# A change to a kernel

A Trainium2 kernel in Tile. Each change is traced through the code before it is run; then its result is given, and at the end why.

## The inputs

From the reference program:

~~~python
D_MODEL = 2048
BATCH = 1
SEQ = 512
DEPTH = 1
CHUNK = 64
HEAD_DIM = 128
N_HEADS_SB = 8
N_HEADS_FOX = 8
W_SB = N_HEADS_SB * HEAD_DIM
W_FOX = N_HEADS_FOX * HEAD_DIM
MIX_WIDTH = W_SB + W_FOX
IN_COLS = 3 * W_SB + 3 * W_FOX + N_HEADS_FOX
D_FF = 4 * D_MODEL
Q_BLOCK = 128
EPS = 1e-6
kernel_name = "hybrid_stickbreaking_fox_block"
_drawn_inputs = setup_inputs
def setup_inputs(seed: int = 0) -> dict:
    key = jax.random.key(seed)
    ks = jax.random.split(key, 12)
    f32 = jnp.float32
    x = jax.random.normal(ks[0], (BATCH, SEQ, D_MODEL), f32)
    g_attn = 1.0 + 0.05 * jax.random.normal(ks[1], (DEPTH, D_MODEL), f32)
    w_in = jax.random.normal(ks[2], (DEPTH, D_MODEL, IN_COLS), f32) * D_MODEL ** -0.5
    b_f = jax.random.uniform(ks[3], (DEPTH, N_HEADS_FOX), f32, 1.0, 4.0)
    g_out_sb = 1.0 + 0.05 * jax.random.normal(ks[4], (DEPTH, W_SB), f32)
    g_out_fox = 1.0 + 0.05 * jax.random.normal(ks[5], (DEPTH, W_FOX), f32)
    w_out = jax.random.normal(ks[6], (DEPTH, MIX_WIDTH, D_MODEL), f32) * MIX_WIDTH ** -0.5
    g_mlp = 1.0 + 0.05 * jax.random.normal(ks[7], (DEPTH, D_MODEL), f32)
    w_up = jax.random.normal(ks[8], (DEPTH, D_MODEL, D_FF), f32) * D_MODEL ** -0.5
    w_down = jax.random.normal(ks[9], (DEPTH, D_FF, D_MODEL), f32) * D_FF ** -0.5
    g_final = 1.0 + 0.05 * jax.random.normal(ks[10], (D_MODEL,), f32)
    return {"x": x, "g_attn": g_attn, "w_in": w_in, "b_f": b_f,
            "g_out_sb": g_out_sb, "g_out_fox": g_out_fox, "w_out": w_out,
            "g_mlp": g_mlp, "w_up": w_up, "w_down": w_down, "g_final": g_final}
def setup_inputs(seed=0):
    import zlib
    import numpy as np
    out = dict(_drawn_inputs(seed))
    spreads = {}
    factors = {}
    for name, (base, spread) in spreads.items():
        noise = np.random.default_rng([zlib.crc32(name.encode()), seed]).standard_normal(out[name].shape)
        drawn = base * np.exp(spread * noise) if base else spread * noise
        out[name] = __import__('jax').numpy.asarray(drawn.astype(out[name].dtype))
    for name, factor in factors.items():
        out[name] = (out[name] * factor).astype(out[name].dtype)
    return out
~~~

## The kernel

This version passes the check below. Parts that the changes do not touch are left out, as marked.

~~~python
from contextlib import ExitStack
import concourse.bass as bass
import concourse.tile as tile
from concourse import mybir
from concourse._compat import with_exitstack
from concourse.masks import make_identity
F32 = mybir.dt.float32
F32R = mybir.dt.float32r
AF = mybir.ActivationFunctionType
ALU = mybir.AluOpType
PSUM = bass.MemoryType.PSUM
P = 128
NT = 512
TB = NT // P
D = 2048
KC = D // P
NH = 8
DFF = 4 * D
EPS = 1e-6
SCALE = P ** -0.5
NEG = -1.0e30
WSB = NH * P
O1 = 6 * WSB
NU = DFF // P // 2
OFF_Q = [896, 1024, 512, 0]
OFF_T = [0, 512, 1024, 896]
@with_exitstack
def block_kernel(ctx, tc, x, g_attn, w_in, b_f, g_out_sb, g_out_fox, w_out, g_mlp, w_up, w_down, g_final, y):
    nc = tc.nc
    pe, act, dve, pool, sp = nc.tensor, nc.scalar, nc.vector, nc.gpsimd, nc.sync
    x = x[0]
    y = y[0]
    w_in, w_out, w_up, w_down = w_in[0], w_out[0], w_up[0], w_down[0]
    cp = ctx.enter_context(tc.tile_pool(name="const", bufs=1))
    wp = ctx.enter_context(tc.tile_pool(name="w", bufs=3))
    cp.tile([P, 96], F32, name="pad0")
    pad = ctx.enter_context(tc.tile_pool(name="pad", bufs=1, side="right"))
    pad.tile([P, 120], F32, name="pad2")
    up_cm = tc.tile_pool(name="u", bufs=1, side="right")
    up = up_cm.__enter__()
    dp = ctx.enter_context(tc.tile_pool(name="dp", bufs=1, space=bass.MemoryType.DRAM))
    acc_cm = tc.tile_pool(name="acc", bufs=4, space=PSUM)
    acc = acc_cm.__enter__()
    lows = [None]
    def split(hi, lo, src, scale=None):
        if scale is None:
            ins = act.copy(hi, src)
            lows[0] = dve.tensor_tensor(lo, src, hi.bitcast(F32), op=ALU.subtract)
        else:
            ins = act.mul(hi, src, scale)
            dve.scalar_tensor_tensor(lo, src, scale, hi.bitcast(F32), op0=ALU.mult, op1=ALU.subtract)
        return ins
    more_parts, turn = [], [0]
    def hi_lo(n):
        turn[0] += 1
        i = turn[0] % (3 + len(more_parts))
        if i >= 3:
            return [w[:, :n] for w in more_parts[i - 3]()]
        return [wp.tile([P, 2 * NT], F32R, tag=f"w{c}", name=f"w{c}")[:, :n] for c in "hl"]
    def load_w(src, a, b):
        raw = wp.tile([P, a, b], F32, tag="wraw", name="wraw")
        src = src if isinstance(src, list) else [src]
        for i, r in enumerate(src):
            n = b // len(src)
            sp.dma_start(raw[:, :, i * n:(i + 1) * n], r)
        out = []
        per = min(a, 2 * NT // b)
        for i in range(0, a, per):
            hi, lo = (w.rearrange("p (a b) -> p a b", a=per) for w in hi_lo(per * b))
            split(hi, lo, raw[:, i:i + per, :])
            out += [(hi[:, j, :], lo[:, j, :]) for j in range(per)]
        return out
    def mm3(out, sh, sl, mh, ml, first, last):
        pe.matmul(out, sh, mh, start=first, stop=False, skip_group_check=True)
        pe.matmul(out, sh, ml, start=False, stop=False, skip_group_check=True)
        pe.matmul(out, sl, mh, start=False, stop=last, skip_group_check=True)
    def rsqrt(out, v, a, b):
        act.activation(a, v, AF.Ln)
        act.activation(a, a, AF.Exp, scale=-0.5)
        dve.scalar_tensor_tensor(b, a, -0.5, v, op0=ALU.mult, op1=ALU.mult)
        dve.tensor_tensor(b, b, a, op=ALU.mult)
        dve.scalar_tensor_tensor(out, b, 1.5, a, op0=ALU.add, op1=ALU.mult)
    def row_rstd(ss, name):
        v = cp.tile([P, TB], F32, name=name + "v")
        dve.tensor_reduce(v, ss, axis=mybir.AxisListType.X, op=ALU.add)
        dve.tensor_scalar(v, v, 1.0 / D, EPS, op0=ALU.mult, op1=ALU.add)
        a = cp.tile([P, TB], F32, name=name + "a")
        b = cp.tile([P, TB], F32, name=name + "b")
        rsqrt(v, v, a, b)
        return v
    def along_free(trp, r, wide):
        for t in range(TB):
            dve.tensor_copy(wide[:, t * P:(t + 1) * P], r[:, t:t + 1].to_broadcast([P, P]))
        ps = trp.tile([P, NT], F32, tag="tr", name="trb")
        for t in range(TB):
            pe.transpose(ps[:, t * P:(t + 1) * P], wide[:, t * P:(t + 1) * P], ident)
        return ps
    def u_tile(c):
        return tuple(up.tile([P, NT], F32R, tag=f"u{p}{c}", name=f"u{p}") for p in "hl")
    ident = cp.tile([P, P], F32, name="ident")
    make_identity(nc, ident)
    g_rows = cp.tile([KC, P], F32, name="g_rows")
    act.dma_start(g_rows, g_attn[0].rearrange("(h p) -> h p", p=P))
    act.preload_act_table_set("natural_log_exp_and_others")
    g_in = cp.tile([P, KC], F32, name="g_in")
    g_rest = cp.tile([P, KC + 2 * NH], F32, name="g_rest")
    g_up, g_sb, g_fx = g_rest[:, :KC], g_rest[:, KC:KC + NH], g_rest[:, KC + NH:]
    bf = cp.tile([P, NH], F32, name="bf")
    cp.tile([P, 16], F32, name="pad1")
    sums = cp.tile([P, TB, 4], F32, name="ss1")
    ss1, last_sum, before_last = sums[:, :, :2], sums[:, 0, 2:3], sums[:, 1, 2:3]
    ss2 = cp.tile([P, TB, 4], F32, name="ss2")
    ss3 = cp.tile([P, TB, 4], F32, name="ss3")
    mixp_cm = tc.tile_pool(name="mix", bufs=1, side="right")
    mixp = mixp_cm.__enter__()
    mixed = mixp.tile([P, 2 * NH, NT], F32, name="mixed")
    with (
        tc.tile_pool(name="hp", bufs=1) as hp,
        tc.tile_pool(name="att", bufs=1, side="right") as at,
    ):
        utri = at.tile([P, P], F32R, name="utri")
        onesr = at.tile([P, P], F32R, name="onesr")
        hH = hp.tile([P, KC, NT], F32R, name="hH")
        hL = hp.tile([P, KC, NT], F32R, name="hL")
        xq = x.rearrange("(t p) c -> p t c", p=P)
        def transpose_x(k, trp):
            c, i = divmod(k, 4)
            ps = trp.tile([P, NT], F32, tag="tr", name="tr")
            for t in range(TB):
                pe.transpose(ps[:, t * P:(t + 1) * P], mixed[:, 4 * c + t, i * P:(i + 1) * P], ident)
            return split(hH[:, k, :], hL[:, k, :], ps, g_in[:, k:k + 1])
        def accumulate_v(c0, m, steps, prepare=None, more=None):
            per = NT // m
            banks = [acc.tile([P, NT], F32, tag="acc", name="accv") for _ in range(2 if more is not None else TB // per)]
            if more is not None:
                banks += [more.tile([P, NT], F32, tag="more", name="accm") for _ in range(2)]
            ps = [banks[t // per][:, t % per * m:(t % per + 1) * m] for t in range(TB)]
            k1 = 0
            for step in steps:
                k0, k1 = k1, k1 + step
                if prepare is not None:
                    prepare(k0, step)
                w = load_w([w_in[k0 * P:(k0 + step) * P, c:c + m // len(c0)].rearrange("(a p) c -> p a c", p=P) for c in c0],
                           step, m)
                for t in range(TB):
                    ts = slice(t * P, (t + 1) * P)
                    for i in range(step):
                        k = k0 + i
                        mm3(ps[t], hH[:, k, ts], hL[:, k, ts], *w[i], k == 0 and t % per == 0, k == KC - 1)
            return ps
        def take_v(ps, pairs=1):
            vs = [tuple(at.tile([P, TB, 2 * P], F32R, tag=f"v{c}", name=f"v{c}", bufs=3) for c in "hl") for _ in range(pairs)]
            for t in range(TB):
                for i, (vh, vl) in enumerate(vs):
                    split(vh[:, t, :], vl[:, t, :], ps[t][:, i * 2 * P:(i + 1) * 2 * P], r1[:, t:t + 1])
            return vs
        def project_q(c0, c, rb):
            ps = acc.tile([P, NT], F32, tag="acc", name="accq")
            step = 8
            for k0 in range(0, KC, step):
                w = load_w(w_in[k0 * P:(k0 + step) * P, c0:c0 + P].rearrange("(a p) c -> p a c", p=P), step, P)
                for i in range(step):
                    k = k0 + i
                    mm3(ps, *w[i], hH[:, k, :], hL[:, k, :], k == 0, k == KC - 1)
            f = at.tile([P, NT], F32, tag="uh4", name="qf")
# ... lines 166 to 169 left out
        def wide(name, dt=F32):
            return at.tile([P, 1280], dt, tag=name, name=name)
        def scores(q, k):
            s = atp.tile([P, 1536], F32, tag="s", name="s")
            for i in (3, 2, 0, 1):
                n = (i + 1) * P
                qs = slice(i * P, (i + 1) * P)
                mm3(s[:, OFF_Q[i]:OFF_Q[i] + n], q[0][:, qs], q[1][:, qs], k[0][:, :n], k[1][:, :n], i != 0, True)
            return s[:, :1280]
        def rows(w):
            return [w[:, OFF_Q[i]:OFF_Q[i] + (i + 1) * P] for i in range(TB)]
        def causal(w, op, fill):
            for d, n in ((w[:, P:1280].rearrange("p (a b) -> p a b", b=384)[:, :, 256:], 3), (w[:, 896:1024], 1)):
                pool.affine_select(out=d, in_=d, compare_op=op, fill=fill, base=0,
                                   pattern=[[0, n], [-1, P]] if n > 1 else [[-1, P]], channel_multiplier=1)
        def weigh(h, v, hc, w, gv, left=2):
            pt = atp.tile([P, 1536], F32, tag="s", name="pt")
# ... lines 187 to 193 left out
            if left == 0:
                oq = atp.tile([P, 1536], F32, tag="s", name="oq")
                o, q = oq[:, :NT], oq[:, NT:2 * NT]
            else:
                o, q = atp.tile([P, NT], F32, tag="o", name="o"), None
# ... lines 199 to 202 left out
            if left == 0:
                os_, ra = (at.tile([P, NT], F32, name=f"{c}_last") for c in ("os", "ra"))
            else:
                os_ = at.tile([P, NT], F32, tag="ul4", name="os")
                ra = at.tile([P, NT], F32, tag="uh5", name="ra")
            if left == 1:
                n1 = at.tile([P, 2 * NT], F32, tag="vh", name="n1", bufs=3)
                n2 = at.tile([P, 2 * NT], F32R, tag="vl", name="n2", bufs=3)
# ... lines 211 to 217 left out
            if q is None:
                q = atp.tile([P, NT], F32, tag="o", name="ssq")
# ... lines 220 to 238 left out
        def attend_fox(h, v, hc, q, k):
            ck = atp.tile([P, NT], F32, tag="o", name="ck")
            pe.matmul(ck, nsel[:, h, :], ckT, start=True, stop=True)
            cb = at.tile([P, NT], F32, tag="ul5", name="cb")
# ... lines 243 to 248 left out
            ml = at.tile([P, P], F32, tag="ml", name="ml")
# ... lines 250 to 260 left out
        order = [NH + h for h in (6, 7, 0, 1, 2, 3, 4, 5)] + list(range(NH))
        def v_columns(h):
            return 2 * WSB + h * P if h < NH else o0 + 2 * WSB + (h - NH) * P
        with tc.tile_pool(name="tr0", bufs=2, space=PSUM) as trp:
            def columns(out, v, n):
                ps = trp.tile([P, NT], F32, tag="tr", name="trg")
                pe.transpose(ps[:, :n], v, ident[:n, :n])
                dve.tensor_copy(out, ps[:, :n])
            def column_vectors(out, *rows):
                n = sum(r.shape[0] for r in rows)
                v = at.tile([n, P], F32, tag="rows", name="rows")
                i = 0
                for r in rows:
                    act.dma_start(v[i:i + r.shape[0], :], r)
                    i += r.shape[0]
                columns(out, v, n)
            X_AT = {0: 1, 1: 1, 2: 2, 4: 2, 6: 2, 8: 4, 12: 4}
# ... lines 278 to 298 left out
            psr = along_free(trp, r1, at.tile([P, NT], F32, tag="uh4", name="rw"))
            rb = at.tile([P, NT], F32, name="rb")
            rbq = at.tile([P, NT], F32, name="rbq")
            act.copy(rb, psr)
            act.mul(rbq, psr, SCALE)
            s = at.tile([P, P], F32, tag="uh5", name="tri")
# ... lines 305 to 307 left out
            one = at.tile([P, P], F32, tag="ul5", name="one")
            pool.memset(one, 1.0)
            dve.tensor_copy(onesr, one)
            nsel = at.tile([P, NH, P], F32R, name="nsel")
# ... lines 312 to 317 left out
        with tc.tile_pool(name="attp", bufs=1, space=PSUM) as atp:
            fl = at.tile([P, TB, NH], F32, name="fl")
            chl = at.tile([P, TB, P], F32, name="chl")
            pool.memset(chl, 0.0)
            cr = at.tile([P, TB, NH], F32R, name="cr")
            cq = at.tile([P, TB, NH], F32, name="cq")
            lf = at.tile([P, TB, 2 * NH], F32R, name="lf")
            fe = at.tile([P, TB, NH], F32, name="fe")
# ... lines 326 to 333 left out
            cps = atp.tile([P, TB, 2 * NH], F32, tag="o", name="cps")
# ... lines 335 to 343 left out
            cT = atp.tile([P, NT], F32, tag="o", name="cT")
            for t in range(TB):
                pe.transpose(cT[:, t * P:(t + 1) * P], chl[:, t, :], ident)
            ckT = at.tile([P, NT], F32R, name="ckT")
            act.copy(ckT, cT)
            for n in range(0, 2 * NH, 2):
                def project(i):
                    h = order[n + i]
                    e = (o0 if h >= NH else 0) + h % NH * P
                    return project_q(e, 2 * i, rbq), project_q(e + WSB, 2 * i + 1, rb)
                def attend(i, qk):
                    h = order[n + i]
                    with tc.high_priority():
                        (attend_fox if h >= NH else attend_sb)(h % NH, v, i, *qk)
                qk = [project(0), project(1)]
                if n == 2 * NH - 2:
# ... lines 360 to 366 left out
    form = ctx.enter_context(tc.tile_pool(name="form", bufs=1, reuse_waits="tile"))
    F = {p: tuple(form.tile([P, KC // 2, 2 * P], F32R, tag=f"f{c}{p}", name=f"f{c}{p}") for c in "hl") for p in range(1, 8)}
    sm = ctx.enter_context(tc.tile_pool(name="sm", bufs=2, reuse_waits="tile"))
    xp_cm = tc.tile_pool(name="xp", bufs=1, reuse_waits="tile")
    xp = xp_cm.__enter__()
    trp_cm = tc.tile_pool(name="tr1", bufs=4, space=PSUM, reuse_waits="tile")
    trp = trp_cm.__enter__()
    xd = [dp.tile([P, TB, NT], F32, name=f"xd{n}") for n in range(4)]
    def a_form(p, c, out, s=None):
        a11, a21, a12, a22 = (c[:, :, i, j:j + 2 * P] for i in range(2) for j in (0, 2 * P))
        s = a22 if s is None else s
        if p == 5:
            dve.tensor_tensor(s, a21, a22, op=ALU.add)
        if p == 6:
            dve.tensor_tensor(s, s, a11, op=ALU.subtract)
        if p == 7:
            dve.tensor_tensor(a21, a11, a21, op=ALU.subtract)
        if p == 3:
            dve.tensor_tensor(a12, a12, s, op=ALU.subtract)
        split(*out, {1: a11, 2: a12, 5: s, 6: s, 4: a22, 7: a21, 3: a12}[p])
    A_ORDER = (1, 4, 5, 6, 2, 7, 3)
    for n in range(4):
        ns = slice(n * NT, (n + 1) * NT)
        ps = [acc.tile([P, NT], F32, tag="acc", name="acco") for _ in range(TB)]
        x2 = xp.tile([P, TB, NT], F32, tag="x2", name="x2")
        for k0 in range(0, 2 * NH, 2):
            e0 = order[k0]
            w = load_w(w_out[e0 * P:(e0 + 2) * P, ns].rearrange("(a p) c -> p a c", p=P), 2, NT)
            ms = []
            for i in range(2):
                ms.append(u_tile((k0 + i) % 4))
                split(*ms[i], mixed[:, e0 + i, :])
            if k0 == 4:
                sp.dma_start(x2, xq[:, :, ns])
            for t in range(TB):
                ts = slice(t * P, (t + 1) * P)
                for i in range(2):
                    mm3(ps[t], ms[i][0][:, ts], ms[i][1][:, ts], *w[i], k0 + i == 0, k0 + i == 2 * NH - 1)
        for t in range(TB):
            dve.tensor_tensor(x2[:, t, :], x2[:, t, :], ps[t], op=ALU.add)
        hr = xp.tile([P, 2, 2, NT], F32, tag="hr", name="hr")
        for i in range(4):
            tr = trp.tile([P, NT], F32, tag="tr", name="tr1")
            for t in range(TB):
                pe.transpose(tr[:, t * P:(t + 1) * P], x2[:, t, i * P:(i + 1) * P], ident)
            k = 4 * n + i
            act.mul(hr[:, i // 2, i % 2, :], tr, g_up[:, k:k + 1])
        sp.dma_start(xd[n], x2)
        s12 = xp.tile([P, 2, 2 * P], F32, tag="s12", name="s12")
        for p in (1, 5, 6, 2, 7, 4, 3):
            if n == 3 and p == 4:
                break
            a_form(p, hr, [f[:, 2 * n:2 * n + 2, :] for f in F[p]], s12)
        for t in range(TB):
            junk = xp.tile([P, NT], F32, tag="junk", name="junk")
            act.activation(junk, x2[:, t, :], AF.Square, accum_out=ss2[:, t, n:n + 1])
    mixp_cm.__exit__(None, None, None)
    up_cm.__exit__(None, None, None)
    trp_cm.__exit__(None, None, None)
    acc_cm.__exit__(None, None, None)
    rw = ctx.enter_context(tc.tile_pool(name="rw", bufs=5, side="right", reuse_waits="tile"))
    ups_cm = tc.tile_pool(name="ups", bufs=2, space=PSUM, reuse_waits="tile")
    ups = ups_cm.__enter__()
    mps_cm = tc.tile_pool(name="mps", bufs=1, space=PSUM, side="right", reuse_waits="tile")
    mps = mps_cm.__enter__()
    M1 = [mps.tile([P, 2, NT], F32, name="m1_0")]
    GROUPS = [(0, 3), (3, 3)] + [(u, 4) for u in range(6, NU - 2, 4)]
    ufd, at_unit = {}, {}
    for u0, n in GROUPS:
        ufd[u0, n] = {p: dp.tile([P, 2, n, 2 * P], F32, name=f"ufd{p}_{u0}") for p in range(1, 8)}
        for j in range(n):
            at_unit[u0 + j] = (u0, n), j
    usd = [dp.tile([P, 2, 2, NT], F32, name=f"usd{u}") for u in range(2)]
    class Unit:
        def __init__(self, u):
            self.u = u
            cols = slice(2 * u * P, 2 * (u + 1) * P)
            rows_ = w_up.rearrange("(a i p) f -> i p a f", i=2, p=P)
            if u == 0:
                self.b = [[wp.tile([P, KC // 2, P], F32, tag="wraw", name="wq") for _ in range(2)] for _ in range(1)]
                for j in range(2):
                    sp.dma_start(self.b[0][j], rows_[0][:, :, j * P:(j + 1) * P])
            else:
                self.b = []
            for i in range(len(self.b), 2):
                raw = rw.tile([P, KC // 2, 2 * P], F32, tag="rw", name="wu")
                sp.dma_start(raw, rows_[i][:, :, cols])
                self.b.append([raw[:, :, j * P:(j + 1) * P] for j in range(2)])
            self.A, self.B, self.C = (ups.tile([P, NT], F32, tag=c, name=f"ps{c}")[:, :2 * P] for c in "abc")
        def product(self, p):
            if p == 2:
                if self.u % 2 == 0:
                    hidden[0] = sg[0].tile([P, 2, 2, NT], F32, tag="c", name="c", bufs=2)
                self.pair = hidden[0]
                self.c = hidden[0][:, self.u % 2]
            (b11, b12), (b21, b22) = self.b
            if p == 5:
                dve.tensor_tensor(b11, b12, b11, op=ALU.subtract)
            if p == 6:
                dve.tensor_tensor(b11, b22, b11, op=ALU.subtract)
            if p == 4:
                dve.tensor_tensor(b21, b21, b11, op=ALU.subtract)
            if p == 7:
                dve.tensor_tensor(b12, b22, b12, op=ALU.subtract)
            hi, lo = (w.rearrange("p (a b) -> p a b", b=P) for w in hi_lo(2 * NT))
            split(hi, lo, {1: b11, 2: b21, 5: b11, 6: b11, 4: b21, 7: b12, 3: b22}[p])
            ps = {1: self.A, 6: self.A, 7: self.A, 4: self.A, 2: self.B, 5: self.C, 3: self.C}[p]
            for a in range(KC // 2):
                mm3(ps, hi[:, a, :], lo[:, a, :], F[p][0][:, a, :], F[p][1][:, a, :], a == 0 and p in (1, 2, 5), a == KC // 2 - 1)
            t1, t2 = slice(0, 2 * P), slice(2 * P, NT)
            if p in (1, 6, 7):
                self.m = sm.tile([P, 2 * P], F32, tag="m6" if p == 6 else "m", name=f"s{p}", bufs=2 if p == 6 else 1)
                act.copy(self.m, self.A)
                if p == 6:
                    self.m6 = self.m
                if p == 1:
                    self.m1 = self.m
            if p == 7:
                dve.tensor_tensor(self.c[:, 1, t2], self.m, self.C, op=ALU.add)
            if p == 2:
                dve.tensor_tensor(self.c[:, 0, t1], self.m1, self.B, op=ALU.add)
            if p == 4:
                act.copy(self.c[:, 0, t2], self.A)
            if p == 3:
                dve.tensor_tensor(self.c[:, 1, t1], self.m6, self.C, op=ALU.add)
                act.activation(self.c, self.c, AF.Relu)
                act.activation(self.c, self.c, AF.Square)
    def store_form(p, c, u):
        st = wp.tile([P, 2, 2, 2 * P], F32R, tag="wraw", name="st")
        a_form(p, c, (st[:, 0], st[:, 1]))
        (g0, j0), (g1, j1) = (at_unit[u + i] for i in range(2))
        if g0 == g1:
            sp.dma_start(ufd[g0][p][:, :, j0:j0 + 2, :], st.bitcast(F32))
        else:
            for i, (g, j) in enumerate(((g0, j0), (g1, j1))):
                sp.dma_start(ufd[g][p][:, :, j, :], st[:, :, i, :].bitcast(F32))
    def store_last(u, h):
        st = wp.tile([P, 2, NT], F32R, tag="wraw", name="su")
        split(st[:, 0], st[:, 1], hidden[0][:, u, h])
        sp.dma_start(usd[u][:, :, h, :], st.bitcast(F32))
    ORDER = (1, 5, 2, 6, 3, 7, 4)
    UF_AT = dict(zip(ORDER, (1, 5, 6, 2, 7, 4, 3)))
    SUM_AT = dict(zip(ORDER[1:], (1, 5, 6, 2, 7, 4)))
    QUADS = [[2, 3], [4, 7]]
    M, uf = {}, {}
    def x2(t, n):
        return M[QUADS[t // 2][n // 2]][:, t % 2, n % 2, :]
    def load_uf(p, group):
        uf[p] = form.tile([P, 2, group[1], 2 * P], F32R, tag=f"fh{UF_AT[p]}", name=f"uf{p}")
        sp.dma_start(uf[p].bitcast(F32), ufd[group][p])
    def load_b(group, db):
        u0, n = group
        rows_ = w_down[2 * u0 * P:2 * (u0 + n) * P].rearrange("(u s p) c -> s p u c", s=2, p=P)
        b = []
        for s in range(2):
            for j in range(2):
                t_ = rw.tile([P, n, NT], F32, tag="rw", name="wd")
                c0 = j * 2 * NT + db * NT
                sp.dma_start(t_, rows_[s][:, :, c0:c0 + NT])
                b.append(t_)
        return b
    def second(p, b, db, n, first):
        b11, b12, b21, b22 = b
        if p == 5:
            dve.tensor_tensor(b11, b12, b11, op=ALU.subtract)
        if p == 6:
            dve.tensor_tensor(b11, b22, b11, op=ALU.subtract)
        if p == 4:
            dve.tensor_tensor(b21, b21, b11, op=ALU.subtract)
        if p == 7:
            dve.tensor_tensor(b12, b22, b12, op=ALU.subtract)
        src = {1: b11, 2: b21, 5: b11, 6: b11, 4: b21, 7: b12, 3: b22}[p]
        ps = M1[db] if p == 1 else dps.tile([P, 2, NT], F32, tag="dps", name="accd")
        for u0 in range(0, n, 2):
            m = min(2, n - u0)
            hi, lo = (w.rearrange("p (a b) -> p a b", a=m) for w in hi_lo(m * NT))
            split(hi, lo, src[:, u0:u0 + m, :])
            for t in range(2):
                ts = slice(t * P, (t + 1) * P)
                for u in range(m):
                    mm3(ps[:, t, :], uf[p][:, 0, u0 + u, ts], uf[p][:, 1, u0 + u, ts], hi[:, u, :], lo[:, u, :],
                        u0 + u == 0 and (first or p != 1), u0 + u == n - 1)
        if p == 1:
            return
        if first:
            if p not in M:
                M[p] = form.tile([P, 2, 2, NT], F32, tag=f"fl{SUM_AT[p]}", name=f"m{p}")
            act.copy(M[p][:, :, db, :], ps)
        else:
            dve.tensor_tensor(M[p][:, :, db, :], M[p][:, :, db, :], ps, op=ALU.add)
    def add_residual(p, db):
        t0, j = {2: (0, 0), 3: (0, 1), 4: (1, 0), 7: (1, 1)}[p]
        r = wp.tile([P, 2, NT], F32, tag="wraw", name="xr")
        sp.dma_start(r, xd[2 * j + db][:, 2 * t0:2 * t0 + 2, :])
        for t in range(2):
            act.mul(r[:, t], r[:, t], v2[:, 2 * t0 + t:2 * t0 + t + 1])
        dve.tensor_tensor(M[p][:, :, db, :], M[p][:, :, db, :], r, op=ALU.add)
        if p == 7:
            dve.tensor_tensor(M[4][:, :, db, :], M[4][:, :, db, :], r, op=ALU.subtract)
    v2 = cp.tile([P, TB], F32, name="v2")
    dve.tensor_reduce(v2, ss2, axis=mybir.AxisListType.X, op=ALU.add)
    dve.tensor_scalar(v2, v2, 1.0 / D, EPS, op0=ALU.mult, op1=ALU.add)
    ev = cp.tile([P, TB], F32, name="ev")
    dve.scalar_tensor_tensor(ev, v2, EPS, v2, op0=ALU.mult, op1=ALU.mult)
    def parts_at(pool_, tag):
        t_ = pool_.tile([P, 2, 2 * NT], F32R, tag=tag, name="wx")
        return [t_[:, 0], t_[:, 1]]
    hidden = {}
    todo, sg = [], []
    old = None
    for u in range(NU + 1):
        new = Unit(u) if u < NU else None
# ... lines 579 to 584 left out
        for i, (who, p) in enumerate(((new, 1), (old, 4), (new, 5), (new, 6), (old, 3), (new, 2), (new, 7))):
            if who is None:
                continue
            who.product(p)
            if u == 0 and p == 6:
                for q in (4, 3):
                    a_form(q, hr, [f[:, 6:, :] for f in F[q]], s12)
                xp_cm.__exit__(None, None, None)
                hx = ctx.enter_context(tc.tile_pool(name="hx", bufs=1, reuse_waits="tile"))
                more_parts.append(lambda: parts_at(hx, "hx"))
                sg_cm = tc.tile_pool(name="sg", bufs=1, reuse_waits="tile")
                sg.append(sg_cm.__enter__())
# ... lines 597 to 602 left out
    mps2_cm = tc.tile_pool(name="mps2", bufs=1, space=PSUM, side="right", reuse_waits="tile")
    M1.append(mps2_cm.__enter__().tile([P, 2, NT], F32, name="m1_1"))
    dps_cm = tc.tile_pool(name="dps", bufs=2, space=PSUM, reuse_waits="tile")
# ... lines 606 to 608 left out
    def last_weights(n, at_):
        raw = rw.tile([P, 4, NT], F32, tag="rw", name="wl")
        f = 2 * (NU - 2)
        sp.dma_start(raw, w_down[f * P:(f + 4) * P, n * NT:(n + 1) * NT].rearrange("(a p) c -> p a c", p=P))
        for u in range(2):
            t_ = at_[u]([P, 2, 2, NT], f"ws{n}_{u}")
            ws[n, u] = (t_[:, 0], t_[:, 1])
            split(t_[:, 0], t_[:, 1], raw[:, 2 * u:2 * u + 2, :])
    def in_form(p):
        return lambda shape, name: form.tile(shape, F32R, tag=f"fh{UF_AT[p]}", name=name)
    def last_hidden(u, *tiles):
        us[u] = []
        for i in range(2):
            t_ = tiles[i]([P, 2, NT], f"us{u}_{i}")
            sp.dma_start(t_.bitcast(F32), usd[u][:, :, i, :])
            us[u].append((t_[:, 0], t_[:, 1]))
# ... lines 625 to 627 left out
    for g, group in enumerate(GROUPS):
        last = g == len(GROUPS) - 1
        for db in range(2):
            if last and db == 1:
                in_w = lambda shape, name: wp.tile(shape, F32R, tag="wraw", name=name)
                last_hidden(0, in_w, in_w)
                last_weights(0, [lambda shape, name, i=i: spare.tile(shape, F32R, name=name) for i in range(2)])
# ... lines 635 to 646 left out
        if g == 1:
            sg_cm.__exit__(None, None, None)
            spare = ctx.enter_context(tc.tile_pool(name="spare", bufs=1, reuse_waits="tile"))
    last_low = lows[0]
    both = form.tile([P, 2, 2, NT], F32R, tag=f"fh{UF_AT[1]}", name="us1")
    last_hidden(1, *(lambda shape, name, i=i: both[:, i] for i in range(2)))
    def closing(db, *sums):
        for o, a, b_ in sums:
            dve.tensor_tensor(*(M1[db] if i == 1 else M[i][:, :, db, :] for i in (o, a, b_)), op=ALU.add)
    def last_product(t, n, pool_, tag):
        ts = slice(t * P, (t + 1) * P)
        ps = pool_.tile([P, NT], F32, tag=tag, name="acce")
        parts = [slice(0, NT)] if (t, n) != (TB - 1, 3) else [slice(0, 2 * P), slice(2 * P, NT)]
        for j, cols in enumerate(parts):
# ... lines 661 to 665 left out
        for j, cols in enumerate(parts):
            x2_ = x2(t, n)[:, cols]
            ins = dve.tensor_tensor(x2_, x2_, ps[:, cols], op=ALU.add)
            junk = spare.tile([P, NT], F32, tag="junk", name="junk3")
# ... lines 670 to 677 left out
    def mean_square(t, tile):
        v, c = tile, 4 if t < TB - 1 else 3
        dve.tensor_reduce(v, ss3[:, t, :c], axis=mybir.AxisListType.X, op=ALU.add)
        dve.tensor_scalar(v, v, 1.0 / D, ev[:, t:t + 1], op0=ALU.mult, op1=ALU.add)
    def last_row(t):
        v, a, b_ = (cp.tile([P, 1], F32, name=f"{c}3{t}") for c in "vab")
# ... lines 684 to 692 left out
        rows_ = y[t * P:(t + 1) * P]
# ... lines 694 to 721 left out
    tps = ctx.enter_context(tc.tile_pool(name="tps", bufs=4, space=PSUM, reuse_waits="tile"))
    acc = ctx.enter_context(tc.tile_pool(name="acc2", bufs=4, space=PSUM, reuse_waits="tile"))
    gf = form.tile([P, D], F32, tag="fl3", name="gf")
    sp.dma_start(gf, g_final.unsqueeze(0).to_broadcast([P, D]))
    act.mul(gf, gf, -0.5)
    last_piece = spare.tile([P, NT], F32, name="last")
# ... lines 728 to 731 left out
    for db in range(2):
# ... lines 733 to 742 left out
_INS = ["x", "g_attn", "w_in", "b_f", "g_out_sb", "g_out_fox", "w_out", "g_mlp", "w_up", "w_down", "g_final"]
_OUTS = [((1, 512, 2048), "float32")]
def kernel(**inputs):
# ... lines 746 to 752 left out
    for name in _INS:
        a = _np.ascontiguousarray(inputs[name])
        arrays[f"in_{name}_dram"] = a
        args.append(nc.dram_tensor(f"in_{name}_dram", a.shape, _mybir.dt.from_np(a.dtype), kind="ExternalInput").ap())
    for i, (shape, dtype) in enumerate(_OUTS):
        dt = _mybir.dt.from_np(_np.dtype(dtype))
        args.append(nc.dram_tensor(f"out_{i}_dram", shape, dt, kind="ExternalOutput").ap())
# ... lines 760 to 765 left out
~~~

## The check

Each version is built for the chip and then run in the instruction-level simulator with its race detector on. The run must end, and the outputs must be finite and agree with the reference within bounds. A version can fail by a data race, a semaphore race, a deadlock, NaN or inf, wrong values, a read of memory that it has not written, or a refusal by the build. The simulator fills memory that was never written with NaN and refuses most reads of bytes that still belong to an earlier tile. Tile gives a tile its slot at its first write; tiles of one tag take their slots in the order in which the code first writes them, while other ready work may be reordered; a deadlock over slots is found when the kernel is built. The race detector takes semaphore waits and drains, with what follows from them, as order. Queue order serves between TensorE's matmuls and transposes, except in the row-tile case below; on another engine it does not order a compute instruction's write after an earlier compute instruction's read, whatever the distance. It also counts as data races, when nothing orders them, two engines on one PSUM bank and 32-partition quadrant, reads included; two matmuls from different row tiles of one tiling mode into one bank and quadrant; and two Pool instructions in which different Q7 cores both read or both write the same 16 partitions, the cores being counted from each operand's start partition. A wait on an engine's compute instruction covers its earlier compute instructions. Most reads of SBUF or PSUM bytes last written under another tensor's name are refused, padding included.

## Change 1, to the kernel above

~~~diff
--- before.py
+++ after.py
@@ -36,6 +36,9 @@
     cp.tile([P, 96], F32, name="pad0")
     pad = ctx.enter_context(tc.tile_pool(name="pad", bufs=1, side="right"))
     pad.tile([P, 120], F32, name="pad2")
+    mixp_cm = tc.tile_pool(name="mix", bufs=1, side="right")
+    mixp = mixp_cm.__enter__()
+    mixed = mixp.tile([P, 2 * NH, NT], F32, name="mixed")
     up_cm = tc.tile_pool(name="u", bufs=1, side="right")
     up = up_cm.__enter__()
     dp = ctx.enter_context(tc.tile_pool(name="dp", bufs=1, space=bass.MemoryType.DRAM))
@@ -111,24 +114,22 @@
     ss1, last_sum, before_last = sums[:, :, :2], sums[:, 0, 2:3], sums[:, 1, 2:3]
     ss2 = cp.tile([P, TB, 4], F32, name="ss2")
     ss3 = cp.tile([P, TB, 4], F32, name="ss3")
-    mixp_cm = tc.tile_pool(name="mix", bufs=1, side="right")
-    mixp = mixp_cm.__enter__()
-    mixed = mixp.tile([P, 2 * NH, NT], F32, name="mixed")
+    wsums = dp.tile([P, NH, 4, 2 * NT], F32, name="wsums")
     with (
         tc.tile_pool(name="hp", bufs=1) as hp,
         tc.tile_pool(name="att", bufs=1, side="right") as at,
     ):
         utri = at.tile([P, P], F32R, name="utri")
         onesr = at.tile([P, P], F32R, name="onesr")
-        hH = hp.tile([P, KC, NT], F32R, name="hH")
-        hL = hp.tile([P, KC, NT], F32R, name="hL")
+        h4 = [[hp.tile([P, 4, NT], F32R, name=f"h{c}{i}") for c in "HL"] for i in range(KC // 4)]
+        hH, hL = ([h4[k // 4][c][:, k % 4, :] for k in range(KC)] for c in range(2))
         xq = x.rearrange("(t p) c -> p t c", p=P)
         def transpose_x(k, trp):
             c, i = divmod(k, 4)
             ps = trp.tile([P, NT], F32, tag="tr", name="tr")
             for t in range(TB):
                 pe.transpose(ps[:, t * P:(t + 1) * P], mixed[:, 4 * c + t, i * P:(i + 1) * P], ident)
-            return split(hH[:, k, :], hL[:, k, :], ps, g_in[:, k:k + 1])
+            return split(hH[k], hL[k], ps, g_in[:, k:k + 1])
         def accumulate_v(c0, m, steps, prepare=None, more=None):
             per = NT // m
             banks = [acc.tile([P, NT], F32, tag="acc", name="accv") for _ in range(2 if more is not None else TB // per)]
@@ -146,7 +147,7 @@
                     ts = slice(t * P, (t + 1) * P)
                     for i in range(step):
                         k = k0 + i
-                        mm3(ps[t], hH[:, k, ts], hL[:, k, ts], *w[i], k == 0 and t % per == 0, k == KC - 1)
+                        mm3(ps[t], hH[k][:, ts], hL[k][:, ts], *w[i], k == 0 and t % per == 0, k == KC - 1)
             return ps
         def take_v(ps, pairs=1):
             vs = [tuple(at.tile([P, TB, 2 * P], F32R, tag=f"v{c}", name=f"v{c}", bufs=3) for c in "hl") for _ in range(pairs)]
@@ -161,7 +162,7 @@
                 w = load_w(w_in[k0 * P:(k0 + step) * P, c0:c0 + P].rearrange("(a p) c -> p a c", p=P), step, P)
                 for i in range(step):
                     k = k0 + i
-                    mm3(ps, *w[i], hH[:, k, :], hL[:, k, :], k == 0, k == KC - 1)
+                    mm3(ps, *w[i], hH[k], hL[k], k == 0, k == KC - 1)
             f = at.tile([P, NT], F32, tag="uh4", name="qf")
             dve.tensor_tensor(f, ps, rb, op=ALU.mult)
             hi, lo = u_tile(c)
@@ -346,6 +347,16 @@
                 pe.transpose(cT[:, t * P:(t + 1) * P], chl[:, t, :], ident)
             ckT = at.tile([P, NT], F32R, name="ckT")
             act.copy(ckT, cT)
+            def sums_of_weights(m):
+                b = mixed[:, :NH].rearrange("p (q a) n -> p q (a n)", a=2)
+                sp.dma_start(b.rearrange("p (s j) c -> p s j c", s=2),
+                             w_out[2 * m * P:2 * (m + 1) * P].rearrange("(s p) (j c) -> p s j c", s=2, j=2))
+                b11, b12, b21, b22 = (b[:, i] for i in range(4))
+                dve.tensor_tensor(b11, b12, b11, op=ALU.subtract)
+                dve.tensor_tensor(b12, b22, b12, op=ALU.subtract)
+                dve.tensor_tensor(b22, b22, b11, op=ALU.subtract)
+                dve.tensor_tensor(b21, b21, b22, op=ALU.subtract)
+                sp.dma_start(wsums[:, m], b)
             for n in range(0, 2 * NH, 2):
                 def project(i):
                     h = order[n + i]
@@ -356,6 +367,9 @@
                     with tc.high_priority():
                         (attend_fox if h >= NH else attend_sb)(h % NH, v, i, *qk)
                 qk = [project(0), project(1)]
+                if n < NH:
+                    sums_of_weights(n)
+                    sums_of_weights(n + 1)
                 if n == 2 * NH - 2:
                     vs = take_v(accumulate_v([v_columns(order[n])], 2 * P, [4] * 4))
                 elif n % 4 == 2:
@@ -364,13 +378,24 @@
                 v = vs.pop(0)
                 for i in range(2):
                     attend(i, qk[i])
+    up_cm.__exit__(None, None, None)
+    acc_cm.__exit__(None, None, None)
     form = ctx.enter_context(tc.tile_pool(name="form", bufs=1, reuse_waits="tile"))
-    F = {p: tuple(form.tile([P, KC // 2, 2 * P], F32R, tag=f"f{c}{p}", name=f"f{c}{p}") for c in "hl") for p in range(1, 8)}
+    A_ORDER = (1, 4, 5, 6, 2, 7, 3)
+    G_ORDER = (1, 5, 6, 2, 7, 3, 4)
+    ROOMS = [f"f{c}{p}" for c in "hl" for p in A_ORDER]
+    G = {p: [form.tile([P, NH, 2 * P], F32R, tag=ROOMS[2 * i + c], name=f"g{p}") for c in range(2)]
+         for i, p in enumerate(G_ORDER)}
+    F = {p: [None, None] for p in A_ORDER}
+    def f_parts(p, a):
+        t_ = F[p][a // 2 % 2]
+        return [t_[:, c, a // 4 * 2 + a % 2, :] for c in range(2)]
+    PAIRS = (0, 1, 4, 5, 6, 7, 2, 3)
     sm = ctx.enter_context(tc.tile_pool(name="sm", bufs=2, reuse_waits="tile"))
     xp_cm = tc.tile_pool(name="xp", bufs=1, reuse_waits="tile")
     xp = xp_cm.__enter__()
-    trp_cm = tc.tile_pool(name="tr1", bufs=4, space=PSUM, reuse_waits="tile")
-    trp = trp_cm.__enter__()
+    ops = ExitStack()
+    trp = ops.enter_context(tc.tile_pool(name="tr1", bufs=2, space=PSUM, side="right", reuse_waits="tile"))
     xd = [dp.tile([P, TB, NT], F32, name=f"xd{n}") for n in range(4)]
     def a_form(p, c, out, s=None):
         a11, a21, a12, a22 = (c[:, :, i, j:j + 2 * P] for i in range(2) for j in (0, 2 * P))
@@ -384,81 +409,18 @@
         if p == 3:
             dve.tensor_tensor(a12, a12, s, op=ALU.subtract)
         split(*out, {1: a11, 2: a12, 5: s, 6: s, 4: a22, 7: a21, 3: a12}[p])
-    A_ORDER = (1, 4, 5, 6, 2, 7, 3)
-    for n in range(4):
-        ns = slice(n * NT, (n + 1) * NT)
-        ps = [acc.tile([P, NT], F32, tag="acc", name="acco") for _ in range(TB)]
-        x2 = xp.tile([P, TB, NT], F32, tag="x2", name="x2")
-        for k0 in range(0, 2 * NH, 2):
-            e0 = order[k0]
-            w = load_w(w_out[e0 * P:(e0 + 2) * P, ns].rearrange("(a p) c -> p a c", p=P), 2, NT)
-            ms = []
-            for i in range(2):
-                ms.append(u_tile((k0 + i) % 4))
-                split(*ms[i], mixed[:, e0 + i, :])
-            if k0 == 4:
-                sp.dma_start(x2, xq[:, :, ns])
-            for t in range(TB):
-                ts = slice(t * P, (t + 1) * P)
-                for i in range(2):
-                    mm3(ps[t], ms[i][0][:, ts], ms[i][1][:, ts], *w[i], k0 + i == 0, k0 + i == 2 * NH - 1)
-        for t in range(TB):
-            dve.tensor_tensor(x2[:, t, :], x2[:, t, :], ps[t], op=ALU.add)
-        hr = xp.tile([P, 2, 2, NT], F32, tag="hr", name="hr")
-        for i in range(4):
-            tr = trp.tile([P, NT], F32, tag="tr", name="tr1")
-            for t in range(TB):
-                pe.transpose(tr[:, t * P:(t + 1) * P], x2[:, t, i * P:(i + 1) * P], ident)
-            k = 4 * n + i
-            act.mul(hr[:, i // 2, i % 2, :], tr, g_up[:, k:k + 1])
-        sp.dma_start(xd[n], x2)
-        s12 = xp.tile([P, 2, 2 * P], F32, tag="s12", name="s12")
-        for p in (1, 5, 6, 2, 7, 4, 3):
-            if n == 3 and p == 4:
-                break
-            a_form(p, hr, [f[:, 2 * n:2 * n + 2, :] for f in F[p]], s12)
-        for t in range(TB):
-            junk = xp.tile([P, NT], F32, tag="junk", name="junk")
-            act.activation(junk, x2[:, t, :], AF.Square, accum_out=ss2[:, t, n:n + 1])
-    mixp_cm.__exit__(None, None, None)
-    up_cm.__exit__(None, None, None)
-    trp_cm.__exit__(None, None, None)
-    acc_cm.__exit__(None, None, None)
-    rw = ctx.enter_context(tc.tile_pool(name="rw", bufs=5, side="right", reuse_waits="tile"))
-    ups_cm = tc.tile_pool(name="ups", bufs=2, space=PSUM, reuse_waits="tile")
-    ups = ups_cm.__enter__()
-    mps_cm = tc.tile_pool(name="mps", bufs=1, space=PSUM, side="right", reuse_waits="tile")
-    mps = mps_cm.__enter__()
-    M1 = [mps.tile([P, 2, NT], F32, name="m1_0")]
-    GROUPS = [(0, 3), (3, 3)] + [(u, 4) for u in range(6, NU - 2, 4)]
-    ufd, at_unit = {}, {}
-    for u0, n in GROUPS:
-        ufd[u0, n] = {p: dp.tile([P, 2, n, 2 * P], F32, name=f"ufd{p}_{u0}") for p in range(1, 8)}
-        for j in range(n):
-            at_unit[u0 + j] = (u0, n), j
-    usd = [dp.tile([P, 2, 2, NT], F32, name=f"usd{u}") for u in range(2)]
     class Unit:
         def __init__(self, u):
             self.u = u
             cols = slice(2 * u * P, 2 * (u + 1) * P)
             rows_ = w_up.rearrange("(a i p) f -> i p a f", i=2, p=P)
-            if u == 0:
-                self.b = [[wp.tile([P, KC // 2, P], F32, tag="wraw", name="wq") for _ in range(2)] for _ in range(1)]
-                for j in range(2):
-                    sp.dma_start(self.b[0][j], rows_[0][:, :, j * P:(j + 1) * P])
-            else:
-                self.b = []
-            for i in range(len(self.b), 2):
+            self.b = []
+            for i in range(2):
                 raw = rw.tile([P, KC // 2, 2 * P], F32, tag="rw", name="wu")
                 sp.dma_start(raw, rows_[i][:, :, cols])
                 self.b.append([raw[:, :, j * P:(j + 1) * P] for j in range(2)])
-            self.A, self.B, self.C = (ups.tile([P, NT], F32, tag=c, name=f"ps{c}")[:, :2 * P] for c in "abc")
-        def product(self, p):
-            if p == 2:
-                if self.u % 2 == 0:
-                    hidden[0] = sg[0].tile([P, 2, 2, NT], F32, tag="c", name="c", bufs=2)
-                self.pair = hidden[0]
-                self.c = hidden[0][:, self.u % 2]
+            self.A = None
+        def parts(self, p):
             (b11, b12), (b21, b22) = self.b
             if p == 5:
                 dve.tensor_tensor(b11, b12, b11, op=ALU.subtract)
@@ -470,9 +432,23 @@
                 dve.tensor_tensor(b12, b22, b12, op=ALU.subtract)
             hi, lo = (w.rearrange("p (a b) -> p a b", b=P) for w in hi_lo(2 * NT))
             split(hi, lo, {1: b11, 2: b21, 5: b11, 6: b11, 4: b21, 7: b12, 3: b22}[p])
+            return hi, lo
+        def multiply(self, p, parts):
+            hi, lo = parts
+            if self.A is None:
+                self.C, self.B, self.A = (ups.tile([P, NT], F32, tag=c, name=f"ps{c}")[:, :2 * P] for c in "cba")
             ps = {1: self.A, 6: self.A, 7: self.A, 4: self.A, 2: self.B, 5: self.C, 3: self.C}[p]
-            for a in range(KC // 2):
-                mm3(ps, hi[:, a, :], lo[:, a, :], F[p][0][:, a, :], F[p][1][:, a, :], a == 0 and p in (1, 2, 5), a == KC // 2 - 1)
+            for a in PAIRS:
+                mm3(ps, hi[:, a, :], lo[:, a, :], *f_parts(p, a), a == PAIRS[0] and p in (1, 2, 5), a == PAIRS[-1])
+        def product(self, p):
+            self.multiply(p, self.parts(p))
+            self.finish(p)
+        def finish(self, p):
+            if p == 2:
+                if self.u % 2 == 0:
+                    hidden[0] = sg[0].tile([P, 2, 2, NT], F32, tag="c", name="c", bufs=2)
+                self.pair = hidden[0]
+                self.c = hidden[0][:, self.u % 2]
             t1, t2 = slice(0, 2 * P), slice(2 * P, NT)
             if p in (1, 6, 7):
                 self.m = sm.tile([P, 2 * P], F32, tag="m6" if p == 6 else "m", name=f"s{p}", bufs=2 if p == 6 else 1)
@@ -491,6 +467,120 @@
                 dve.tensor_tensor(self.c[:, 1, t1], self.m6, self.C, op=ALU.add)
                 act.activation(self.c, self.c, AF.Relu)
                 act.activation(self.c, self.c, AF.Square)
+    aps, cps, bps = (ops.enter_context(tc.tile_pool(name=f"{c}ps", bufs=1, space=PSUM, reuse_waits="tile")) for c in "acb")
+    A, C, B = (q.tile([P, 2, NT], F32, name=f"acco{c}") for c, q in zip("acb", (aps, cps, bps)))
+    S_OF = xp.tile([P, NH, 2 * P], F32, tag="hr1", name="s12")
+    out_rows = w_out.rearrange("(m s p) c -> s p m c", s=2, p=P)
+    def g_form(p, m0, m1):
+        a_form(p, mixed[:, 2 * m0:2 * m1].rearrange("p (m s) n -> p m s n", s=2), [g[:, m0:m1, :] for g in G[p]], S_OF[:, m0:m1, :])
+    def out_piece(p, db, m0):
+        raw = wp.tile([P, 2, NT], F32, tag="wraw", name="wo")
+        cols = slice(db * NT, (db + 1) * NT)
+        if p in (1, 2, 3):
+            i, j = {1: (0, 0), 2: (1, 0), 3: (1, 1)}[p]
+            sp.dma_start(raw, out_rows[i][:, m0:m0 + 2, j * 2 * NT:(j + 1) * 2 * NT][:, :, cols])
+        else:
+            sp.dma_start(raw, wsums[:, m0:m0 + 2, {5: 0, 7: 1, 4: 2, 6: 3}[p], cols])
+        hi, lo = (w.rearrange("p (a b) -> p a b", a=2) for w in hi_lo(2 * NT))
+        split(hi, lo, raw)
+        ps = {2: B, 5: C, 3: C}.get(p, A)
+        for t in range(2):
+            ts = slice(t * P, (t + 1) * P)
+            for i in range(2):
+                mm3(ps[:, t, :], G[p][0][:, m0 + i, ts], G[p][1][:, m0 + i, ts], hi[:, i, :], lo[:, i, :],
+                    m0 + i == 4 and p in (1, 5, 2), m0 + i == 3)
+    hr, x2 = [None, None], {}
+    def begin(t, j, db):
+        x2[t, j] = xp.tile([P, 2, NT], F32, tag="x2", name="x2", bufs=3)
+        sp.dma_start(x2[t, j], xq[:, 2 * t:2 * t + 2, (2 * j + db) * NT:(2 * j + db + 1) * NT])
+    def take(p):
+        for q, ps in {1: [((0, 0), A)], 5: [((1, 1), C)], 6: [((0, 1), A)], 2: [((0, 0), B)], 7: [((1, 1), A)],
+                      3: [((0, 1), C)], 4: [((1, 0), A)]}[p]:
+            for t in range(2) if p == 4 else [slice(0, 2)]:
+                dve.tensor_tensor(x2[q][:, t, :], x2[q][:, t, :], ps[:, t, :], op=ALU.add)
+    def turn_quarter(t0, j, db):
+        n = 2 * j + db
+        x_ = x2[t0, j]
+        if hr[j] is None:
+            hr[j] = xp.tile([P, 2, 2, NT], F32, tag=f"hr{j}", name="hr")
+        for a in range(2):
+            tr = trp.tile([P, 2, 2 * P], F32, tag="tr", name="tr1")
+            for i in range(2):
+                for t in range(2):
+                    pe.transpose(tr[:, i, t * P:(t + 1) * P], x_[:, t, (2 * a + i) * P:(2 * a + i + 1) * P], ident)
+            for i in range(2):
+                k = 4 * n + 2 * a + i
+                act.mul(hr[j][:, a, i, t0 * 2 * P:(t0 + 1) * 2 * P], tr[:, i, :], g_up[:, k:k + 1])
+        sp.dma_start(xd[n][:, 2 * t0:2 * t0 + 2, :], x_)
+        squares.append((t0, n, x_))
+    squares = []
+    def take_squares():
+        t0, n, x_ = squares.pop(0)
+        for t in range(2):
+            act.activation(x_[:, t, :], x_[:, t, :], AF.Square, accum_out=ss2[:, 2 * t0 + t, n:n + 1])
+    def left_form(p, db, j):
+        if F[p][db] is None:
+            F[p][db] = form.tile([P, 2, 4, 2 * P], F32R, tag=f"f{'hl'[db]}{p}", name=f"f{p}")
+        a_form(p, hr[j], [F[p][db][:, c, 2 * j:2 * j + 2, :] for c in range(2)])
+    for db in range(2):
+        begin(0, 0, db)
+        if db == 0:
+            for p in (1, 5):
+                g_form(p, 4, 8)
+                g_form(p, 0, 2)
+                for m0 in (4, 6, 0):
+                    out_piece(p, db, m0)
+            for p in (6, 2, 3, 7, 4):
+                g_form(p, 4, 8)
+                g_form(p, 0, 2)
+            for p in (1, 5, 6, 2, 3, 7, 4):
+                g_form(p, 2, 4)
+            mixp_cm.__exit__(None, None, None)
+            rw = ctx.enter_context(tc.tile_pool(name="rw", bufs=5, side="right", reuse_waits="tile"))
+        for i, p in enumerate(G_ORDER):
+            for m0 in (2,) if db == 0 and p in (1, 5) else (4, 6, 0, 2):
+                out_piece(p, db, m0)
+            if p == 1:
+                begin(1, 1, db)
+            if p == 5:
+                begin(0, 1, db)
+            if p == 7:
+                begin(1, 0, db)
+            take(p)
+            if db == 1:
+                for q in A_ORDER[2 * i:2 * i + 2]:
+                    for j in range(2):
+                        left_form(q, 0, j)
+                if p == 2:
+                    hr = [None, None]
+            if len(squares) > 0 and p != 4:
+                take_squares()
+            if p in (2, 7, 3):
+                turn_quarter(*{2: (0, 0), 7: (1, 1), 3: (0, 1)}[p], db)
+            if db == 1 and p == 6:
+                units = [Unit(u) for u in range(2)]
+            if db == 1 and p == 3:
+                for q in (1, 2):
+                    for j in range(2):
+                        left_form(q, 1, j)
+                for q in (4, 5, 6):
+                    left_form(q, 1, 1)
+        if db == 1:
+            begun = [units[0].parts(1), units[0].parts(2)]
+        turn_quarter(1, 0, db)
+    ops.close()
+    ups_cm = tc.tile_pool(name="ups", bufs=2, space=PSUM, reuse_waits="tile")
+    ups = ups_cm.__enter__()
+    mps_cm = tc.tile_pool(name="mps", bufs=1, space=PSUM, side="right", reuse_waits="tile")
+    mps = mps_cm.__enter__()
+    M1 = [mps.tile([P, 2, NT], F32, name="m1_0")]
+    GROUPS = [(0, 3), (3, 3)] + [(u, 4) for u in range(6, NU - 2, 4)]
+    ufd, at_unit = {}, {}
+    for u0, n in GROUPS:
+        ufd[u0, n] = {p: dp.tile([P, 2, n, 2 * P], F32, name=f"ufd{p}_{u0}") for p in range(1, 8)}
+        for j in range(n):
+            at_unit[u0 + j] = (u0, n), j
+    usd = [dp.tile([P, 2, 2, NT], F32, name=f"usd{u}") for u in range(2)]
     def store_form(p, c, u):
         st = wp.tile([P, 2, 2, 2 * P], F32R, tag="wraw", name="st")
         a_form(p, c, (st[:, 0], st[:, 1]))
@@ -563,19 +653,40 @@
         dve.tensor_tensor(M[p][:, :, db, :], M[p][:, :, db, :], r, op=ALU.add)
         if p == 7:
             dve.tensor_tensor(M[4][:, :, db, :], M[4][:, :, db, :], r, op=ALU.subtract)
-    v2 = cp.tile([P, TB], F32, name="v2")
-    dve.tensor_reduce(v2, ss2, axis=mybir.AxisListType.X, op=ALU.add)
-    dve.tensor_scalar(v2, v2, 1.0 / D, EPS, op0=ALU.mult, op1=ALU.add)
-    ev = cp.tile([P, TB], F32, name="ev")
-    dve.scalar_tensor_tensor(ev, v2, EPS, v2, op0=ALU.mult, op1=ALU.mult)
     def parts_at(pool_, tag):
         t_ = pool_.tile([P, 2, 2 * NT], F32R, tag=tag, name="wx")
         return [t_[:, 0], t_[:, 1]]
     hidden = {}
     todo, sg = [], []
     old = None
+    for p in (1, 2):
+        units[0].multiply(p, begun[p - 1])
+    units[0].finish(1)
+    begun.append(units[1].parts(1))
+    left_form(4, 1, 0)
+    left_form(5, 1, 0)
+    units[1].multiply(1, begun[2])
+    left_form(6, 1, 0)
+    for p in (7, 3):
+        left_form(p, 1, 1)
+        left_form(p, 1, 0)
+    while squares:
+        take_squares()
+    v2 = cp.tile([P, TB], F32, name="v2")
+    dve.tensor_reduce(v2, ss2, axis=mybir.AxisListType.X, op=ALU.add)
+    dve.tensor_scalar(v2, v2, 1.0 / D, EPS, op0=ALU.mult, op1=ALU.add)
+    ev = cp.tile([P, TB], F32, name="ev")
+    dve.scalar_tensor_tensor(ev, v2, EPS, v2, op0=ALU.mult, op1=ALU.mult)
+    xp_cm.__exit__(None, None, None)
+    hx = ctx.enter_context(tc.tile_pool(name="hx", bufs=1, reuse_waits="tile"))
+    more_parts.append(lambda: parts_at(hx, "hx"))
+    sg_cm = tc.tile_pool(name="sg", bufs=1, reuse_waits="tile")
+    sg.append(sg_cm.__enter__())
+    units[0].finish(2)
+    units[1].finish(1)
+    units[1].product(2)
     for u in range(NU + 1):
-        new = Unit(u) if u < NU else None
+        new = None if u == NU else units[u] if u < 2 else Unit(u)
         if u == NU - 1:
             for p in ORDER:
                 load_uf(p, GROUPS[0])
@@ -583,17 +694,9 @@
         if new is None:
             second(1, b_first, 0, GROUPS[0][1], True)
         for i, (who, p) in enumerate(((new, 1), (old, 4), (new, 5), (new, 6), (old, 3), (new, 2), (new, 7))):
-            if who is None:
+            if who is None or who is new and u < 2 and p in (1, 2):
                 continue
             who.product(p)
-            if u == 0 and p == 6:
-                for q in (4, 3):
-                    a_form(q, hr, [f[:, 6:, :] for f in F[q]], s12)
-                xp_cm.__exit__(None, None, None)
-                hx = ctx.enter_context(tc.tile_pool(name="hx", bufs=1, reuse_waits="tile"))
-                more_parts.append(lambda: parts_at(hx, "hx"))
-                sg_cm = tc.tile_pool(name="sg", bufs=1, reuse_waits="tile")
-                sg.append(sg_cm.__enter__())
             if todo and i in (0, 2, 4, 5):
                 store_form(*todo.pop(0))
             if p == 3 and who.u % 2 == 1 and who.u < NU - 2:
~~~

### Trace

1. The diff in order:
 - `mix` opens on the right before `u`. DRAM tile `wsums` [128,8,4,1024] is added.
 - `hH`/`hL` become lists of slices of eight [128,4,512] tiles.
 - `sums_of_weights` uses `mixed[:, :NH]` as scratch and stores to `wsums`.
 - `up` and `acc` close early. G tiles, and later F tiles, share 14 `form` tags. `xp` holds `x2` (3 slots), `hr0` and `hr1`.
 - `Unit` is split into `parts`, `multiply` and `finish`, with order `PAIRS`.
 - The output projection becomes seven products over PSUM A, C, B. `rw` opens inside it.
 - Units 0 and 1 start before the loop, and `xp` closes before it.

2. Pools. The right stack is pad, mix, u, att. The with block ends att, then `up_cm` and later `mixp_cm` exit, so the order is last in, first out. On the left, `xp` closes above `sm` and `form`, then `hx` and `sg` open (8+16 KiB in the 28 that `xp` had).

3. Space is near the limit, so the changed parts are summed in bytes. Old projection peak beyond cp, wp, form, sm and pad: u 8×2048=16384, mix 32768, xp 8192+8192+2048+2048=20480, together 69632. New `xp` is 2×8192+3×4096=28672. With mix: 61440. With `rw` 5×8192=40960: 69632, equal to the old peak. In attention, mix, u and att are all open as before, and the h tiles are 8×8192=65536, as before.

4. PSUM banks. `tr1` has 2; A, C, B have 2 each, so 8. `ops.close()` follows the last `turn_quarter`; then ups 3×2 and mps 2 give 8. `acc` is closed before them.

5. Does the scratch damage head results? It runs for n=0,2,4,6, m=0..7. `order[0:8]` is 14,15,8..13, and `mixed[:, :8]` belongs to heads 0..7, first attended at n=8. The store in `attend_fox` and `weigh` is left out; the projection reads `mixed` by head index in both versions. The x held there is read earlier in the code, and Tile orders the overwrite. Later head writes wait on the DMA that reads `b`.

6. The sums. b11=b12−b11 (product 5), b12=b22−b12 (7), b22=b22−b12+b11 (6, reading new b11), b21=b21−that (4). At `sums_of_weights` line two, `dve.tensor_tensor(b12, b22, b12` reads raw b22 and b12, as needed. The index map `{5: 0, 7: 1, 4: 2, 6: 3}` matches positions b11, b12, b21, b22. All eight m are stored before the first `out_piece` reads them.

7. G forms. Calls run 1,5,6,2,3,7,4 per m range. S is in `S_OF[:, m0:m1]`, so a22 stays raw for 4. Product 2 takes a12 before 3 changes it; 5 takes a21 before 7 does. Ranges 4..8, 0..2, 2..4 cover all eight.

8. Accumulation. Skill page "PSUM — Partial Sum Buffer" says a first matmul clears the bits of its bank over the written quadrants, and later ones add where bits are set. Each `ps[:, t, :]` is one bank. The start is `m0 + i == 4 and p in (1, 5, 2)`. In db=0, p=1 goes 4,6,0 into A, p=5 goes 4,6,0 into C, then m0=2 for each: start first, stop at 3. Products 6, 7 and 4 add to A, and 3 adds to C. For db=1, p=1 starts A anew after take(4) has read it.

9. Results. (0,0) gets M1 then M2; (1,1) gets M5, then M1+M6+M7; (0,1) gets M1+M6, then M5+M3; (1,0) gets M1+M6+M7+M4, the flipped sign lying in b21−T2. These are the four blocks. Take(5) reads C before 3 is added, and take(6) reads A before 7. VectorE reads two banks from one PSUM tensor, which is one PSUM input with one SBUF input.

10. Do three `x2` slots lock? At p=7 `begin(1, 0)` is the fourth tile, while (0,0) is still due a square in `take_squares` later in that trip. That square needs only the transposes and the `xd` DMA of (0,0), both earlier, and nothing from the new tile; it can be scheduled ahead. In db=1, (0,0) takes the slot of (1,1), squared at p=3. `begin(1,1)` needs (0,1) squared in trip p=1, and `begin(0,1)` needs (1,0) squared in trip p=5. Each waiting load feeds only its own tile, so no cycle forms.

11. Does F overwrite live G? G1 has fh1,fh4; G5 fh5,fh6; G6 fh2,fh7; G2 fh3,fl1; G7 fl4,fl5; G3 fl6,fl2; G4 fl7,fl3. In db=1, trips 0..3 write F fh1,fh4 / fh5,fh6 / fh2,fh7 / fh3 after those products. Trip p=3 writes fl1, fl2, fl4, fl5, fl6, whose users (2, 3, 7) are done. fl7 and fl3 come after product 4. Both shapes are 8192 bytes.

12. `hr`. The db=0 forms go 1,4,5,6,2,7,3, with S in a22 after 4 took it; `hr` is renewed at p=2 after form 3. `S_OF` shares `hr1`, but is last used before the first turn of (1,1). In db=1 at p=3, forms 1 and 2 need token half 0 of j=0 and j=1, turned at p=2 and just before at p=3. Forms 4,5,6 on j=1 need (1,1), turned at p=7. The j=0 forms and the rest follow the last turn. No unwritten quarter is read.

13. F index. Pair a=4j+2db+a'. `a // 2 % 2` gives db and `a // 4 * 2 + a % 2` gives 2j+a'. For a=6: db 1, index 2; for a=3: db 1, index 1. `PAIRS` covers 0..7 and its first carries the start.

14. Units. Parts 1 and 2 read raw b11 and b21 before 5 changes b11. The early units take 4 of 5 `rw` slots, and unit 2 gets one after unit 0 finishes at u=1. Three held `parts` match `wp` bufs=3, and the first is consumed without the third. Tag `m` has one slot: unit 0's m1 is read in `finish(2)` before unit 1's `finish(1)` writes it; unit 1 reads its m1 in `product(2)` before unit 0's product 7. `hidden[0]` is made by unit 0 and shared with unit 1. The skip in the loop avoids repeating 1 and 2.

15. Names. `x2` as a dictionary is used only before `def x2` runs; `take_squares` holds its own tile. `rw`, `ups` and `sg` exist before their uses. All 16 `ss2` entries are written before `v2`: the final `while squares` empties two, and then `xp` closes. Both halves of every `xd[n]` are stored. Left-out lines that may index `hH` are not judged.

16. Weighed: no printed line leads to a failure. The riskiest access is the fourth `x2` load over a tile with its square still to come; that square depends on nothing later, which closes it. Next is the exact space match in step 3, then rounding from seven-product sums, already used in the MLP with the same three-part multiply. The forecast is a pass, with remaining doubt on left-out lines and builder space accounting.

Verdict before the run: it passes the check (chance of passing: 85 in 100).

### Result

The version passed the check.

## Why change 1 passed

A near version read memory that it had not written, or went out of bounds:

~~~text
RuntimeError: Attempt to read data for sbuf tensor ss2_91 (id: 13) accessed memory that's partially uninitialized
~~~

From that version to this one:

~~~diff
--- before.py
+++ after.py
@@ -654,9 +654,4 @@
         if p == 7:
             dve.tensor_tensor(M[4][:, :, db, :], M[4][:, :, db, :], r, op=ALU.subtract)
-    v2 = cp.tile([P, TB], F32, name="v2")
-    dve.tensor_reduce(v2, ss2, axis=mybir.AxisListType.X, op=ALU.add)
-    dve.tensor_scalar(v2, v2, 1.0 / D, EPS, op0=ALU.mult, op1=ALU.add)
-    ev = cp.tile([P, TB], F32, name="ev")
-    dve.scalar_tensor_tensor(ev, v2, EPS, v2, op0=ALU.mult, op1=ALU.mult)
     def parts_at(pool_, tag):
         t_ = pool_.tile([P, 2, 2 * NT], F32R, tag=tag, name="wx")
@@ -678,4 +673,9 @@
     while squares:
         take_squares()
+    v2 = cp.tile([P, TB], F32, name="v2")
+    dve.tensor_reduce(v2, ss2, axis=mybir.AxisListType.X, op=ALU.add)
+    dve.tensor_scalar(v2, v2, 1.0 / D, EPS, op0=ALU.mult, op1=ALU.add)
+    ev = cp.tile([P, TB], F32, name="ev")
+    dve.scalar_tensor_tensor(ev, v2, EPS, v2, op0=ALU.mult, op1=ALU.mult)
     xp_cm.__exit__(None, None, None)
     hx = ctx.enter_context(tc.tile_pool(name="hx", bufs=1, reuse_waits="tile"))
~~~

The most breakable point is the row statistic `v2`, which `dve.tensor_reduce(v2, ss2, ...)` takes from all 16 entries of `ss2`.

The old loop wrote them all inside `for n in range(4)`, so any later place was safe. Now `turn_quarter` queues each square in `squares`, and `take_squares` writes two entries per call. The projection queues eight items, four per `db`. It pops two in `db` 0 (at p = 7 and 3) and four in `db` 1 (at 1, 5, 7, 3).

Two remain: tokens half 0 with n = 3, and tokens half 1 with n = 1. That makes 4 of the 16 entries unwritten. The loop `while squares: take_squares()` writes them, and here `v2` is computed below it.

The near version computed `v2` above `parts_at`, before that loop. Its message says the read of `ss2_91` found memory "partially uninitialized", which fits 12 written entries and 4 missing ones. Moving the five `v2`/`ev` lines is the whole difference.

The rule that decides comes from the check and the message: most reads of bytes never written are refused, as `dve.tensor_reduce(v2, ss2, ...)` was. In straight code like this, Tile by itself puts a read behind only those writes of its tile that are already traced, so the order of the code decides.

On a chip. No chip run of this version is shown, and a pass in the simulator leaves that open.

The trace in hindsight. The forecast was right. Step 15 decided it: "the final `while squares` empties two", before `v2`. The recount agrees: 8 queued, 6 popped, 2 left, 16 entries written.

Step 14 is false in "Three held `parts`": both entries of `begun` are multiplied before `units[1].parts(1)` is made, so at most two are held in code order. Its finding on `wp` slots stands.

The sums 69632 and 28672 in step 3, the tag map in step 11 and the index map in step 13 recount correctly.

The result settles the exact space match and the `x2` slot order for this build, and that the projection's rounding stays within bounds. Step 16 ranked the `x2` slots above the `ss2` order that the near version broke. Step 5 rested partly on left-out lines of `attend_fox` and `weigh`.

To carry over. When a change defers writes into a queue that is drained later, count pushes and pops to the point of each whole-tile reader, and check that the final drain stands above that reader in the code.
